# A change to a kernel

A Trainium2 kernel in raw Bass. Each change is traced through the code before it is run; then its result is given, and at the end why.

## The inputs

From the reference program:

~~~python
D_MODEL = 1024
BATCH = 1
SEQ = 256
DEPTH = 1
SB_HEADS = 8
SB_HEAD_DIM = 64
MLA_HEADS = 8
QK_NOPE_DIM = 64
QK_ROPE_DIM = 32
V_HEAD_DIM = 64
Q_LORA_RANK = 256
KV_LORA_RANK = 128
SB_WIDTH = SB_HEADS * SB_HEAD_DIM
MLA_WIDTH = MLA_HEADS * V_HEAD_DIM
D_MIX = SB_WIDTH + MLA_WIDTH
IN_COLS = 3 * SB_WIDTH + Q_LORA_RANK + KV_LORA_RANK + QK_ROPE_DIM
D_FF = 2816
CONV_WIDTH = 3
PLE_DIM = 256
Q_BLOCK = 128
ROPE_THETA = 10000.0
NORM_EPS = 1e-6
MAX_POS_OFFSET = 4096
CHUNK = 64
D_MIX_2 = D_MODEL
C_CONV = D_MIX_2 // 4
CONV_WIDTH_2 = 31
N_HEADS = 8
HEAD_DIM = 64
D_ATT = N_HEADS * HEAD_DIM
D_Q_LAT = 256
D_KV_LAT = 128
IDX_HEADS = 8
IDX_DIM = 64
TOPK_MAX = 256
C_POOL = D_MIX_2 // 4
POOL_WINDOWS = (2, 4, 8, 16)
POOL_GROUP = C_POOL // 4
N_GROUPS = 4
EXPERTS_PER_GROUP = 8
N_EXPERTS = N_GROUPS * EXPERTS_PER_GROUP
D_EXPERT = 512
MOE_BLOCK = 128
EPS = 1e-6
IN_SPLITS = (C_CONV, C_CONV, D_Q_LAT, D_KV_LAT, IDX_HEADS * IDX_DIM, IDX_DIM, IDX_HEADS, C_POOL)
def setup_inputs(seed=0):
    out = dict(first_inputs(seed))
    for name, value in second_inputs(seed + 1).items():
        if name != "x":
            out[name + "_2"] = value
    return out
def setup_inputs(seed=0):
    import zlib
    import numpy as np
    out = dict(_drawn_inputs(seed))
    spreads = {}
    factors = {'conv_b': 6.183,
     'g_ple_gate': 5.526,
     'b_ple_gate': 8.0,
     'norm1_g_2': 8.0,
     'conv_b_2': 52.749,
     'conv_ln_g_2': 8.0,
     'conv_ln_b_2': 50.986,
     'q_norm_g_2': 8.0,
     'kv_norm_g_2': 8.0,
     'w_uq_2': 3.159,
     'w_uk_2': 3.061,
     'pool_scale_2': 5.623,
     'norm2_g_2': 5.33,
     'router_g_b_2': 8.0,
     'router_e_b_2': 8.0}
    for name, (base, spread) in spreads.items():
        noise = np.random.default_rng([zlib.crc32(name.encode()), seed]).standard_normal(out[name].shape)
        drawn = base * np.exp(spread * noise) if base else spread * noise
        out[name] = __import__('jax').numpy.asarray(drawn.astype(out[name].dtype))
    for name, factor in factors.items():
        out[name] = (out[name] * factor).astype(out[name].dtype)
    return out
~~~

## The kernel

This version passes the check below. Parts that the changes do not touch are left out, as marked.

~~~python
import math
import itertools
import concourse.bass as bass
from concourse import mybir
from contextlib import ExitStack
import numpy as np
F32 = mybir.dt.float32
F32R = mybir.dt.float32r
I32 = mybir.dt.int32
ALU = mybir.AluOpType
ACT = mybir.ActivationFunctionType
AX = mybir.AxisListType
S = 256
# ... lines 14 to 32 left out
NCOLS = 0
# ... lines 34 to 36 left out
CONSTS = [("ident", 128), ("ntri", 128), ("ones", 128), ("freq", 1), ("sign", 1), ("rev", 16), ("iota", 32), ("rcount", 512)]
# ... lines 38 to 42 left out
STREAM = ([("win", 1), ("win", 3), ("win", 2), ("wqkv", 0)] + [("modw", j) for j in range(4, 10)] + [("wo", 0), ("wo", 1)]
          + [("wup", j) for j in range(7)] + [("modw", 0)] + [("wup", j) for j in range(7, 11)]
          + [("wdown", 0), ("modw", 1), ("wdown", 1), ("wdown", 2), ("modw", 2), ("wdown", 3), ("modw", 3), ("wdown", 4), ("wdown", 5)]
          + [("wple", 0), ("wgate", 0), ("modw", 10), ("wgate", 1), ("modw", 11)] + [("win2", j) for j in range(4)] + [("wsm2", 0), ("wout2", 0), ("wout2", 1)]
          + [("exps", j) for j in (0, 4, 1, 5, 2, 10, 11, 12, 13, 14, 15, 16)] + [("exps", j) for j in range(19, 96)])
# ... lines 48 to 54 stand in the diff
        self.sem, self.step, self.value, self.final, self.at = sem, step, 0, 0, {}
    def __getitem__(self, key):
        return (self.sem, self.at[key]) if key in self.at or Program.counted else None
# ... lines 58 to 60 left out
    def then_inc(self, signal, *key):
        signal.value += signal.step
        signal.at[key[0] if len(key) == 1 else key] = signal.value
        if self.ins is not None:
            self.ins.then_inc(signal.sem, signal.step)
        return (signal.sem, signal.value)
# ... lines 67 to 70 left out
    def wait_ge(self, *marks):
        for mark in marks:
            if mark is None:
                continue
            sem, value = mark
            if value > self.passed.get(id(sem), 0):
                self.passed[id(sem)] = value
                if self.e is not None:
                    self.e.wait_ge(sem, value)
    def matmul(self, o, l, r, start, stop):
        return Issue(self.e and self.e.matmul(o, l, r, start=start, stop=stop, skip_group_check=True))
    def transpose(self, o, i, ident):
        return Issue(self.e and self.e.transpose(o, i, ident))
    def activation(self, o, i, f, **kw):
        return Issue(self.e and self.e.activation(o, i, f, **kw))
    def copy(self, o, i, scale=1.0):
        return Issue(self.e and self.e.activation(o, i, ACT.Copy, scale=scale))
    def tables(self, name):
        return Issue(self.e and self.e.preload_act_table_set(name))
    def tensor_copy(self, o, i):
        return Issue(self.e and self.e.tensor_copy(o, i))
    def tensor_tensor(self, o, a, b, op):
        return Issue(self.e and self.e.tensor_tensor(o, a, b, op))
# ... lines 94 to 97 left out
    def scalar_tensor_tensor(self, o, a, s, b, op0, op1):
        return Issue(self.e and self.e.scalar_tensor_tensor(out=o, in0=a, scalar=s, in1=b, op0=op0, op1=op1))
# ... lines 100 to 117 left out
def build(nc, A, out):
    with ExitStack() as ctx:
# ... lines 120 to 128 left out
        g_pre_mix, xT = xg[:, 0:8], xg[:, 8:2056]
        with nc.sbuf_tensor("fr_h", [128, 2048], F32R) as fr_h:
            pass
        hT = sb("hT", [128, 2048])
        sq = sb("sq", [128, 2048])
        yT = sb("yT", [128, 2048])
        with nc.sbuf_tensor("fr", [128, 17408], F32R) as fr:
            pass
        ar = sb("ar", [128, 17408])
        cols = sb("cols", [128, NCOLS])
        con = sb("con", [128, NCON])
        flag = sb("flag", [128, 1], I32)
        rb = sb("rb", [128, 2, S])
        sd = sb("sd", [128, 2, S])
        misc = sb("misc", [128, 304])
        ps = ctx.enter_context(nc.psum_tensor("ps", [128, 8, 512], F32))
# ... lines 145 to 151 left out
        pe_mod, act_mod, dve_mod, pool_mod = signals("mod")
        pe_soft, act_soft, dve_soft, pool_soft = signals("soft")
        pe_wo, act_wo, dve_wo, pool_wo = signals("wo")
        pe_joint, act_joint, dve_joint, pool_joint = signals("joint")
        pe_up, act_up, dve_up, pool_up = signals("up")
# ... lines 157 to 172 left out
        def slot(name, j):
            i = PLACE[name, j]
            return ring[:, i * SLOT:(i + 1) * SLOT]
        def loaded(name, j, half=0):
            return ring_in[PLACE[name, j]][name, j, half]
        def col(name, k=0, n=1):
            o = COL[name][0] + k
            return cols[:, o:o + n]
# ... lines 181 to 183 left out
        def tile(buf, k, o=0):
            return buf[:, o + k * S:o + (k + 1) * S]
        def bank(b, lo=0, hi=512):
            return ps[:, b, lo:hi]
        def half(b, m):
            return ps[:, b, m * S:m * S + S]
        def wide(ap, n):
            return ap.rearrange("p (o t) -> p o t", o=1).broadcast_to([128, n, ap.shape[1]])
        def by(ap, n):
            return ap.rearrange("p (n t) -> p n t", t=n)
# ... lines 194 to 199 left out
        ident, ntri, ones = cn("ident"), cn("ntri"), cn("ones")
        eps, nones = misc[:, 0:1], misc[:, 128:256]
# ... lines 202 to 205 left out
        cond, modp, pA, rxo = 15104, 6144, 16384, 17152
        KVU = 2048
        oT, lat = hT, yT
        pos_i = ar[:, 15360:15360 + S].bitcast(I32)
        rx0 = ar[:, rxo:rxo + S]
        x_hi, x_lo = fr[:, qm:qm + 2048], fr_r[:, 0:2048]
        cm = yT[:, 1536:1920]
        cmv = by(cm, 128)[:, 0:3:2, :]
# ... lines 214 to 219 stand in the diff
        part_at.update({("lat", k): (2, 3, 4, 5, 0, 1, 2, 3)[k] for k in range(8)})
        part_at.update({("v", k): (4, 5, 0, 1, 2, 4, 5, 0)[k] for k in range(8)})
# ... lines 222 to 226 left out
        OX, OW = (0, 2048), [4096, 5120] + [7680 + 1024 * k for k in range(6)]
        WO_ORDER = [(0, 0), (0, 1), (0, 2), (0, 3), (1, 0), (1, 1), (1, 2), (1, 3)] + [(n, k) for n in range(2) for k in range(4, 8)]
        def wo_part(n, k):
# ... lines 230 to 236 stand in the diff
            buf, o = (fr, WP + 1024 * (n % 4)) if n % 4 < 2 else (fr_h, 1024 * (n % 4 - 2))
            return buf[:, o:o + 512], buf[:, o + 512:o + 1024]
        def conv_place(j, part_):
            o = 1024 * (j % 2) + 512 * part_
# ... lines 241 to 246 stand in the diff
        pT, eT, brow = 0, 512, 2560
        GX, GW = (4096, 6144), [8192 + 1024 * k for k in range(6)] + [WP, WP + 1024]
        ZB = {(0, 0): 6, (1, 0): 7, (0, 1): 0, (1, 1): 1}
        def gate_part(n, k):
            return slot("wgate", n)[:, 512 * k:512 * k + 512], fr[:, GW[k]:GW[k] + 512], fr[:, GW[k] + 512:GW[k] + 1024]
# ... lines 252 to 256 left out
        ut = misc[:, 128:256]
# ... lines 258 to 276 left out
        sums = ar[:, 768:1024]
# ... lines 278 to 355 left out
        def tensor(pe):
# ... lines 357 to 363 left out
            def idle_products(n, b):
                for _ in range(n):
                    pe.matmul(bank(b, 256, 384), ident, ident, True, True)
            def turned_over(b, r):
                for j in range(2):
                    t = pe.matmul(bank(b, 128 * j, 128 * j + 128), r[:, j:j + 1].broadcast_to([128, 128]), ident, True, True)
                return t
            def mod_half(j, kk, *free):
                mod_slot(j, *free, parts=(kk,))
# ... lines 373 to 381 left out
                if kk:
                    t.then_inc(pe_mod, "slot", j)
# ... lines 384 to 390 stand in the diff
                return pe.matmul(o, pe_l, pe_r, start, stop)
            pe.wait_ge(dve_in["zeros"])
            for _ in range(5):
                pe.matmul(half(7, 0), yT[:, 0:128], yT[:, 0:256], True, True)
# ... lines 395 to 401 left out
            column_sums(0, [(tile(sq, k), act_in["sq", k // 4]) for k in range(8)]).then_inc(pe_in, "sums")
            for k in range(8):
                _, wh, wl = part("k", k)
                for group in ([range(4)] if k < 7 else [range(2), range(2, 4)]):
                    pe.wait_ge(act_in["hi", "k", k], dve_in["x_lo", k])
# ... lines 407 to 413 left out
                if k == 0:
                    pe.wait_ge(act_in["sums"])
                    pe.matmul(half(0, 1), ones, sd[:, 0, :], True, True).then_inc(pe_in, "total")
# ... lines 417 to 451 left out
            for k in range(8):
                _, wh, wl = part("lat", k)
# ... lines 454 to 465 left out
            for k in range(8):
                _, wh, wl = part("v", k)
# ... lines 468 to 553 left out
            pe.wait_ge(act_wo["sums", 0])
            pe.matmul(half(7, 1), ones, sd[:, 0, :], True, True).then_inc(pe_wo, "total", 0)
# ... lines 556 to 565 left out
            def out_products(j, n, ks):
                o = bank(2 * j + n)
                for k in ks:
                    _, wh, wl = wo_part(n, k)
                    xh, xl = (fr[:, x + S * k + 128 * j:x + S * k + 128 * j + 128] for x in OX)
                    pe.wait_ge(act_wo["hi", n, k], act_wo["x_hi", k])
                    pe.matmul(o, xh, wh, k == 0, False)
                    pe.wait_ge(dve_wo["x_lo", k])
                    pe.matmul(o, xl, wh, False, False)
                    pe.wait_ge(pool_wo["lo", n, k] if ("lo", n, k) in POOL_WO else dve_wo["lo", n, k])
                    pe.matmul(o, xh, wl, False, k == 7).then_inc(pe_wo, j, n, k)
            pe.wait_ge(act_soft["mla", "turned", 3])
            for n in range(2):
                for j in range(2):
                    out_products(j, n, range(4))
# ... lines 581 to 586 stand in the diff
                for j in range(2):
                    out_products(j, n, range(4, 8))
            def to_features(name, TB, tokens=(0, 1), apart=False):
                for j in tokens:
                    pe.wait_ge(dve_joint[name, "dg", j], dve_joint[name, "mt", j, 1])
                    for k in range(8):
                        b, o = ((2 + k // 2, 128 * (k % 2)) if j else (k // 4, 128 * k % 512)) if apart else (k // 2, (k % 2) * S + 128 * j)
                        t = pe.matmul(bank(TB[b], o, o + 128), mt[:, 1024 * j + 128 * k:1024 * j + 128 * k + 128],
                                      dg[:, 128 * j:128 * j + 128], True, True)
                        if k % 2:
                            t.then_inc(pe_joint, name, "turn", j, k // 2)
            def token_sums(name, b, *free):
                pe.wait_ge(*free)
                column_sums(b, [(tile(sq, k), act_joint[name, "xsq", k // 2]) for k in range(8)]).then_inc(pe_joint, name, "sums")
            def token_columns(name, b):
                pe.wait_ge(act_joint[name, "sums"])
                for j in range(2):
                    t = pe.matmul(ps[:, b, S + j:S + j + 1], sd[:, 0, 128 * j:128 * j + 128], ones[:, 0:1], True, True)
# ... lines 605 to 641 stand in the diff
                o = bank(DB[j, n])
                pe.wait_ge(dve_down["lo", f, n], pool_up["f_lo", f // 2])
                if f == 0:
                    pe.wait_ge(act_joint["mix", "rroot"], dve_up["h", 7], dve_joint["mix", "x", 3])
                pe.matmul(o, fh, wh, f == 0, False)
                pe.matmul(o, fh, wl, False, False)
                return pe.matmul(o, fl, wh, False, f == 21)
# ... lines 649 to 657 left out
            def embed(j, n, *free):
                pe.wait_ge(loaded("wple", 0), landed["p"]["all"], *free)
                for k in range(2):
                    t = pe.matmul(bank(5 + j), ar[:, pT + k * S + 128 * j:pT + k * S + 128 * j + 128],
                                  slot("wple", 0)[:, k * 1024 + 512 * n:k * 1024 + 512 * n + 512], k == 0, k == 1)
                t.then_inc(pe_gate, "e", j, n)
            def gate(j, n, k):
                _, wh, wl = gate_part(n, k)
                xh, xl = (fr[:, o + S * k + 128 * j:o + S * k + 128 * j + 128] for o in GX)
                o = bank(ZB[j, n])
                pe.wait_ge((pool_gate if ("lo", n, k) in POOL_GATE else dve_gate)["lo", n, k], dve_gate["x_lo", k])
# ... lines 669 to 681 stand in the diff
                    gate(j, 0, k)
                if k == 4:
                    token_sums("ffn", 3, dve_joint["ffn", "x", 7])
                    token_columns("ffn", 3)
# ... lines 686 to 688 left out
            pe.wait_ge(act_joint["ffn", "rroot"], dve_gate["z", 0, 0], dve_gate["z", 1, 0], act_gate["e", 0, 1])
            to_features("ple", (2, 3, 6, 7, 0, 1), (0,), apart=True)
            mod_half(10, 1)
            idle_products(6, 5)
            to_features("ple", (2, 3, 6, 7, 0, 1), (1,), apart=True)
            mod_half(11, 0)
            token_sums("ple", 2, dve_joint["ple", "x", 1])
# ... lines 696 to 698 left out
            pe.wait_ge(dve_joint["ple", "rrecip"], dve_joint["ple", "x", 3])
            turned_over(3, misc[:, 126:128]).then_inc(pe_joint, "ple", "over")
            idle_products(4, 5)
            pe.wait_ge(loaded("win2", 0), dve_gate["z", 0, 1], dve_gate["z", 1, 1])
            def second_products(o, j, k, c, p, start):
                _, wh, wl = second_part(j, k)
# ... lines 705 to 1019 left out
        def scalar(act):
            def row_root(o, i, dim):
                return act.activation(o, i, ACT.Sqrt, bias=eps, scale=1.0 / dim)
# ... lines 1023 to 1031 left out
                    act.copy(tile(x_hi, k), tile(hT, k)).then_inc(act_in, "x_hi", k)
# ... lines 1033 to 1118 left out
            def turned(kind, i, p):
# ... lines 1120 to 1130 left out
                act.copy(tile(fr, k, OX[0]), tile(hT, k)).then_inc(act_wo, "x_hi", k)
# ... lines 1132 to 1144 left out
            scale = 96 ** -0.5
# ... lines 1146 to 1173 left out
            def weight_rounded(n, src, signal, *key):
                act.copy(weight_place(n)[0], src).then_inc(signal, *key)
            def up_rounded(j, k):
                act.wait_ge(loaded("wup", j), pe_up[(8 * j + k - 4) // 8, (k - 4) % 8] if 8 * j + k > 3 else None)
                weight_rounded(8 * j + k, slot("wup", j)[:, 512 * k:512 * k + 512], act_up, "hi", j, k)
            def token_square(name, j, n, src):
                i = 2 * j + n
                act.activation(sq[:, 512 * i:512 * i + 512], src, ACT.Square, accum_out=partial[:, i:i + 1]).then_inc(act_joint, name, "sq", j, n)
            def token_root(name, j):
                act.wait_ge(dve_joint[name, "total", j])
                row_root(fac[:, 2 + j:3 + j], fac[:, j:j + 1], 1024).then_inc(act_joint, name, "root", j)
            def x_squares(name):
                for i in range(4):
                    act.wait_ge(dve_joint[name, "x", 2 * i + 1])
                    act.activation(sq[:, i * 512:(i + 1) * 512], xT[:, i * 512:(i + 1) * 512], ACT.Square).then_inc(act_joint, name, "xsq", i)
            def joint_row(name, b, c):
                act.wait_ge(pe_joint[name, "sums"])
                act.copy(sd[:, 0, :], half(b, 0)).then_inc(act_joint, name, "sums")
                act.wait_ge(pe_joint[name, "cols"])
                row_root(misc[:, c:c + 2], ps[:, b, S:S + 2], 32 * 1024).then_inc(act_joint, name, "rroot")
            up_rounded(0, 0)
            up_rounded(0, 1)
            for n in range(2):
                for j in range(2):
                    act.wait_ge(pe_wo[j, n, 7])
                    token_square("mix", j, n, bank(2 * j + n))
                    if n:
# ... lines 1201 to 1216 stand in the diff
                    conv_base(j, 0)
                elif step == 3:
                    conv_base(j, 1)
                elif step == 5:
                    act.wait_ge(dve_up["conv", j, 0])
                    act.activation(conv_place(j, 0), conv_place(j, 0), ACT.Gelu_apprx_tanh).then_inc(act_up, "gelu", j)
# ... lines 1223 to 1235 stand in the diff
                act.wait_ge(loaded("wdown", f // 4), pe_up[10, 4 + i] if i < 4 else pe_down[DOWN_ORDER[i - 4]])
                weight_rounded(i, down_src(f, n), act_down, "hi", f, n)
                if i > 1 and i % 2 == 0:
                    conv_step(10, i // 2)
                if (f, n) == (8, 1):
                    act.activation(misc[:, 2:3], eps, ACT.Sqrt).then_inc(act_down, "tables")
# ... lines 1242 to 1255 left out
            def gate_input(k):
                act.wait_ge(dve_joint["ffn", "x", k])
                act.copy(tile(fr, k, GX[0]), tile(xT, k), col("g_ple_gate", k)).then_inc(act_gate, "x_hi", k)
# ... lines 1259 to 1383 left out
                act.activation(tile(sq, k % 4) if k else sums, tile(xT, k), ACT.Square).then_inc(act_out2, "xsq", k)
# ... lines 1385 to 1401 left out
            def row(i, o):
# ... lines 1403 to 1433 left out
        def vector(dve):
            def rest(signal, name, k, ready):
                src, hi, lo = part(name, k)
                dve.wait_ge(ready)
                dve.tensor_tensor(lo, src, hi.bitcast(F32), ALU.subtract).then_inc(signal, "lo", name, k)
# ... lines 1439 to 1446 left out
                    dve.tensor_tensor(tile(x_lo, k), tile(hT, k), tile(x_hi, k).bitcast(F32), ALU.subtract).then_inc(dve_in, "x_lo", k)
# ... lines 1448 to 1531 left out
            for i in range(4):
# ... lines 1533 to 1535 left out
                dve.tensor_tensor(x1, by(ps[R, b, :], S), cb, ALU.mult).then_inc(dve_lat, "q_cos", i)
                dve.wait_ge(dve_lat["qm", i - 1] if i else None)
                t = dve.tensor_tensor(x2, by(ps[RS, b, :], S), sb_, ALU.mult).then_inc(dve_lat, "q_sin", i)
# ... lines 1539 to 1543 left out
            def maxima(kind, i, s, mask, scale):
# ... lines 1545 to 1551 left out
                dve.tensor_scalar(m[:, 4:8], m[:, 0:4], -scale, None, ALU.mult).then_inc(dve_soft, kind, "max", i)
# ... lines 1553 to 1560 left out
                        dve.tensor_scalar(x, x, m[:, 12 + c:13 + c], None, ALU.mult).then_inc(dve_soft, kind, "shares", i)
            def mod_sum(s):
                j = (6, 8, 10)[s]
# ... lines 1564 to 1570 stand in the diff
                dve.tensor_tensor(o, turned, mb, ALU.add).then_inc(dve_mod, "mod", s)
            def out_rest(n, k):
                src, hi, lo = wo_part(n, k)
                dve.wait_ge(act_wo["hi", n, k])
                dve.tensor_tensor(lo, src, hi.bitcast(F32), ALU.subtract).then_inc(dve_wo, "lo", n, k)
            def out_input(k):
                hi, lo = (tile(fr, k, o) for o in OX)
                dve.wait_ge(act_wo["x_hi", k])
                dve.tensor_tensor(lo, tile(hT, k), hi.bitcast(F32), ALU.subtract).then_inc(dve_wo, "x_lo", k)
            def group_factor(g):
                dve.wait_ge(act_wo["root", g])
                dve.reciprocal(rb[:, g, :], sd[:, g, :]).then_inc(dve_wo, "r", g)
            def group_norm(k):
                g = k // 4
                dve.wait_ge(dve_wo["r", g], act_stick["osq", 1] if g == 0 else act_wo["osq", 1])
                dve.scalar_tensor_tensor(tile(hT, k), tile(hT, k), col("g_grp", k), rb[:, g, :], ALU.mult, ALU.mult).then_inc(dve_wo, "norm", k)
            mla_s, mla_mask, scale = (yT[:, 0:768], yT[:, 768:1536]), wide(cm, 2), 96 ** -0.5
# ... lines 1588 to 1592 left out
            maxima("mla", 2, mla_s[0], mla_mask, scale)
            mod_sum(0)
            maxima("mla", 3, mla_s[1], mla_mask, scale)
# ... lines 1596 to 1601 left out
            out_input(0)
            out_rest(0, 1)
            for k in range(1, 4):
# ... lines 1605 to 1613 stand in the diff
            for k in range(4, 8):
                out_rest(0, k)
            out_rest(1, 4)
            out_rest(1, 6)
            def token_copy(name, j, n, src, *free):
                i = 2 * j + n
                dve.wait_ge(act_joint[name, "sq", j, n], *free)
                dve.tensor_copy(mt[:, 512 * i:512 * i + 512], src).then_inc(dve_joint, name, "mt", j, n)
            def token_total(name, j):
                dve.wait_ge(act_joint[name, "sq", j, 1])
                dve.tensor_tensor(fac[:, j:j + 1], partial[:, 2 * j:2 * j + 1], partial[:, 2 * j + 1:2 * j + 2], ALU.add).then_inc(
                    dve_joint, name, "total", j)
            def token_diagonal(name, j):
                dve.wait_ge(act_joint[name, "root", j])
                t = dve.reciprocal(fac[:, 4 + j:5 + j], fac[:, 2 + j:3 + j]).then_inc(dve_joint, name, "recip", j)
                dve.wait_ge(t)
                dve.tensor_scalar(dg[:, 128 * j:128 * j + 128], ident, fac[:, 4 + j:5 + j], None, ALU.mult).then_inc(dve_joint, name, "dg", j)
# ... lines 1631 to 1637 left out
            def add_turned(name, k, b, gain):
                x = tile(xT, k)
                dve.wait_ge(pe_joint[name, "turn", 0, k // 2], pe_joint[name, "turn", 1, k // 2])
                dve.scalar_tensor_tensor(x, half(b, k % 2), gain, x, ALU.mult, ALU.add).then_inc(dve_joint, name, "x", k)
            def joint_row(name, c):
# ... lines 1643 to 1661 stand in the diff
                if i > 0:
                    dve.wait_ge(dve_mod["column", i - 1])
                t = dve.products_sum(sq[:, 1024:2048], slot("modw", j)[:, o:o + 1024], sq[:, 0:1024], mod[:, i:i + 1]).then_inc(dve_mod, "column", i)
                if i == 15:
                    dve.wait_ge(t)
                    dve.tensor_tensor(mod[:, 0:16], mod[:, 0:16], col("mod_b", 0, 16), ALU.add).then_inc(dve_mod, "first")
            DOWN_COLUMNS = range(7, 41, 3)
# ... lines 1669 to 1675 stand in the diff
            def conv_step(j, step):
                if step == 2:
                    conv_tap(j, 0, 1)
                elif step == 3:
                    conv_tap(j, 0, 2)
                elif step == 4:
# ... lines 1682 to 1695 stand in the diff
                hi, lo = weight_place(i)
                dve.wait_ge(act_down["hi", f, n])
                dve.tensor_tensor(lo, down_src(f, n), hi.bitcast(F32), ALU.subtract).then_inc(dve_down, "lo", f, n)
                if i in DOWN_COLUMNS:
                    mod_column(4 + DOWN_COLUMNS.index(i))
                if i > 3 and i % 2 == 0:
                    conv_step(10, i // 2)
            tokens_leave("ffn", DB, pool_up["f_lo", 10])
            def gate_input(k):
                hi, lo = (tile(fr, k, o) for o in GX)
                dve.wait_ge(act_gate["x_hi", k])
                dve.scalar_tensor_tensor(lo, tile(xT, k), col("g_ple_gate", k), hi.bitcast(F32), ALU.mult, ALU.subtract).then_inc(dve_gate, "x_lo", k)
# ... lines 1708 to 1712 left out
            for k in range(0, 8, 2):
# ... lines 1714 to 1717 left out
                dve.tensor_tensor(lo, src, hi.bitcast(F32), ALU.subtract).then_inc(dve_gate, "lo", 1, k)
            def add_turned_tokens(j, k):
                x = tile(xT, k)[:, 128 * j:128 * j + 128]
                b, o = ((6, 7, 0, 1)[k // 2], 128 * (k % 2)) if j else ((2, 3)[k // 4], 128 * (k % 4))
                dve.wait_ge(pe_joint["ple", "turn", j, k // 2 if j else k // 2 | 1])
                dve.scalar_tensor_tensor(x, bank(b, o, o + 128), col("g_post_ple", k), x, ALU.mult, ALU.add).then_inc(
# ... lines 1724 to 1746 left out
                dve.tensor_tensor(lo, src, hi.bitcast(F32), ALU.subtract).then_inc(dve_in2, "lo", j, k)
# ... lines 1748 to 1771 left out
                    dve.tensor_tensor(lo, src, hi.bitcast(F32), ALU.subtract).then_inc(dve_in2, "lo", 2)
# ... lines 1773 to 1847 left out
            dve.tensor_tensor(sums, sums, tile(sq, 3), ALU.add).then_inc(dve_out2, "squares")
# ... lines 1849 to 1914 left out
            t = dve.tensor_tensor(denom, denom, gs, ALU.mult).then_inc(dve_route, "both")
# ... lines 1916 to 1959 left out
        def gpsimd(pool):
# ... lines 1961 to 1963 left out
            def spread_cond(i, t, *free):
# ... lines 1965 to 1968 left out
                return pool.tensor_copy(by(c, 32)[:, :, 0], silu_c).then_inc(pool_mod, "cond", i)
# ... lines 1970 to 1987 left out
            def rest(signal, key, src, hi, lo, t, ready):
                pool.wait_ge(t, ready)
                return pool.tensor_tensor(lo, src, hi.bitcast(F32), ALU.subtract).then_inc(signal, *key)
            for n, k in ((0, 2), (1, 5), (1, 7)):
                t = rest(pool_wo, ("lo", n, k), *wo_part(n, k), t, act_wo["hi", n, k])
            def conv_step(j, step, t):
                g, v = conv_place(j, 0), conv_place(j, 1)
                if step == 6:
                    pool.wait_ge(t, act_up["gelu", j], dve_up["conv", j, 1])
                    t = pool.tensor_tensor(g, g, v, ALU.mult).then_inc(pool_up, "f", j)
                elif step == 7:
# ... lines 1999 to 2010 stand in the diff
            t = spread_cond(1, t, pe_down[21, 1, 1])
            for n, ks in ((0, range(8)), (1, range(1, 8, 2))):
                for k in ks:
                    t = rest(pool_gate, ("lo", n, k), *gate_part(n, k), t, act_gate["hi", n, k])
            pool.wait_ge(t, dve_joint["ple", "x", 7])
            t = pool.tensor_tensor(ut, ones, ntri, ALU.add).then_inc(pool_conv, "ut")
            t = pool.memset(upad[:, :, 0:30], 0.0).then_inc(pool_conv, "pad")
            pool.wait_ge(t)
            t = pool.memset(by(ar[:, p2:pu + 544], 272)[:, :, 0:16], 0.0).then_inc(pool_conv, "zero")
# ... lines 2020 to 2024 left out
            pool.wait_ge(t, dve_mod["mod", 2])
# ... lines 2026 to 2028 left out
            t = pool.tensor_tensor(by(cvec, S), by(cvec, S), wide(mu, 2), ALU.subtract).then_inc(pool_conv, "d")
# ... lines 2030 to 2052 left out
                t = pool.tensor_tensor(sums, sums, tile(sq, k % 4), ALU.add).then_inc(pool_out2, "squares", k)
# ... lines 2054 to 2058 left out
        def used(name, j, half=1):
# ... lines 2060 to 2074 left out
        def sync(sp):
# ... lines 2076 to 2082 left out
            def ring_load(name, j):
                n = {("win", 3): 3584, ("wqkv", 0): 3072, ("wdown", 5): 2048, ("wple", 0): 2048, ("win2", 3): 2048,
                     ("wsm2", 0): 3104}.get((name, j), SLOT)
                if name == "exps" and j in (12, 13, 14):
                    for h in range(2):
                        sp.wait_ge(*used(*BEFORE[name, j], h))
# ... lines 2089 to 2091 left out
                if (name, j) == ("modw", 5):
                    sp.wait_ge(pe_in["q", 7])
                elif (name, j) in BEFORE:
                    sp.wait_ge(*used(*BEFORE[name, j]))
                if (name, j) == ("win", 1):
                    n = 2048
                    sp.dma_start(slot(name, j)[:, 0:n], A[name][j][:, 0:n]).then_inc(ring_in[PLACE[name, j]], name, j, 0)
                    sp.dma_start(slot(name, j)[:, n:SLOT], A[name][j][:, n:SLOT]).then_inc(landed["k4"], "all")
                    return
                sp.dma_start(slot(name, j)[:, 0:n], A[name][j][:, 0:n]).then_inc(ring_in[PLACE[name, j]], name, j, 0)
            def more_load(j, name, *free, places=(0, 8)):
                lo = 0
                sp.wait_ge(*free)
                for i, o in enumerate(more[j]):
                    n = o.shape[1]
                    if places[0] <= i < places[1]:
                        sp.dma_start(o, A["exps"][j][:, lo:lo + n]).then_inc(landed[name], "all")
                    lo += n
            for name, j in STREAM[:-2]:
                if (name, j) == ("wple", 0):
                    sp.wait_ge(pe_up[10, 7])
                    sp.dma_start(ar[:, pT:pT + 512], A["pT"]).then_inc(landed["p"], "all")
                    sp.dma_start(ar[:, brow:brow + 1024], A["brow"]).then_inc(landed["brow"], "all")
                ring_load(name, j)
# ... lines 2116 to 2122 stand in the diff
                elif (name, j) == ("exps", 2):
                    more_load(8, "more8", dve_in2["mask"], pool_conv["pm"], places=(0, 2))
# ... lines 2125 to 2133 left out
            sp.wait_ge(*used(*BEFORE["exps", j]))
            for i, lo, n in ((2, 0, 2048), (3, 2048, 2048), (4, 4096, 2048), (5, 6144, 1024), (6, 7168, 1024)):
                if i == 4:
                    j = 12 * END + 11
                    sp.wait_ge(*used(*BEFORE["exps", j]))
                o, lo = last_place(i), lo % SLOT
                sp.dma_start(ring[:, o:o + n], A["exps"][j][:, lo:lo + n]).then_inc(landed[f"last{i - 2}"], "all")
            for j in range(2):
                sp.wait_ge(act_end["out", j], dve_end["out", j])
                sp.dma_start(out[:, 1024 * j:1024 * j + 1024], sq[:, 1024 * j:1024 * j + 1024]).then_inc(stored, "out", j)
# ... lines 2144 to 2241 left out
                dve.tensor_scalar(over_row(ex), gTt, con[0:32, o:o + 1], None, ALU.mult).then_inc(over_dve, "row", ex)
# ... lines 2243 to 2282 left out
        for main, over in engines:
# ... lines 2284 to 2360 left out
        for half in range(2):
# ... lines 2362 to 2400 left out
        lo = 64 * (g % 2)
# ... lines 2402 to 2430 left out
~~~

## The check

Each version is built for the chip and then run in the instruction-level simulator with its race detector on. The run must end, and the outputs must be finite and agree with the reference within bounds. A version can fail by a data race, a semaphore race, a deadlock, NaN or inf, wrong values, a read of memory that it has not written, or a refusal by the build. The simulator fills memory that was never written with NaN and refuses most reads of bytes that still belong to an earlier tile.

## Change 1, to the kernel above

~~~diff
--- before.py
+++ after.py
@@ -48,7 +48,7 @@
 PLACE = dict(zip(STREAM, itertools.chain((1, 2, 3, 4, 5), itertools.cycle((0, 1, 2, 3, 6, 4, 5)))))
 BEFORE = {x: y for i, x in enumerate(STREAM) for y in [z for z in STREAM[:i] if PLACE[z] == PLACE[x]][-1:]}
 POOL_WO = {("lo", 0, 2), ("lo", 1, 5), ("lo", 1, 7)}
-POOL_UP = {("lo", 0, k) for k in (0, 1, 2, 3, 5, 7)} | {("lo", j, k) for j in range(1, 11) for k in (3, 7)}
+POOL_UP = {("lo", 0, k) for k in range(4)} | {("lo", 1, k) for k in range(3)} | {("lo", j, k) for j in range(1, 11) for k in (3, 7)}
 POOL_GATE = {("lo", 0, k) for k in range(8)} | {("lo", 1, k) for k in range(1, 8, 2)}
 class Signal:
     def __init__(self, sem, step=1):
@@ -214,6 +214,7 @@
         rcol, silu_c, mod, small = misc[:, 4:6], misc[:, 8:16], misc[:, 256:304], misc[:, 16:48]
         R, R2, RS = slice(64, 96), slice(64, 128), slice(96, 128)
         OB = (6, 7)
+        TOTAL_BANK = (5, 4, 5)
         part_place = [fr[:, vm:vm + 1024], fr_r[:, 2048:3072], fr_r[:, 3072:4096], fr[:, wT:wT + 1024], fr[:, vS:vS + 1024],
                       fr[:, 15360:16384]]
         part_at = {("k", k): (0, 1, 2, 3, 4, 5, 0, 1)[k] for k in range(8)}
@@ -230,7 +231,8 @@
             o = OW[WO_ORDER.index((n, k)) % 8]
             return slot("wo", n)[:, 512 * k:512 * k + 512], fr[:, o:o + 512], fr[:, o + 512:o + 1024]
         XH, XL, FH, FL, WP = 0, 2048, 4096, 9728, 15360
-        FB = (0, 1, 4, 5)
+        RH, RL = 11264, 13312
+        FB = (4, 5, 0, 1)
         DB = {(0, 0): 2, (0, 1): 3, (1, 0): 6, (1, 1): 7}
         partial, fac, mt, dg = misc[:, 56:60], misc[:, 72:78], yT, rb[:, 0, :]
         def weight_place(n):
@@ -241,6 +243,8 @@
             return yT[:, o:o + 512]
         def up_bank(j, part_):
             return FB[(2 * j + part_) % 4]
+        def up_out(j, part_):
+            return bank(up_bank(j, part_)) if j else ar[:, RH + 512 * part_:RH + 512 * part_ + 512]
         DOWN_ORDER = [(f, n) for f in range(20) for n in range(2)] + [(f, n) for n in range(2) for f in (20, 21)]
         def down_src(f, n):
             return slot("wdown", f // 4)[:, (f % 4) * 1024 + 512 * n:(f % 4) * 1024 + 512 * n + 512]
@@ -384,7 +388,7 @@
             def mod_total(s, *free):
                 pe.wait_ge(dve_mod["sum", s], *free)
                 for c in range(4):
-                    t = pe.matmul(ps[:, 5, 4 * c:4 * c + 4], ar[:, modp + 128 * c:modp + 128 * c + 128], ident[:, 0:128:32], True, True)
+                    t = pe.matmul(ps[:, TOTAL_BANK[s], 4 * c:4 * c + 4], ar[:, modp + 128 * c:modp + 128 * c + 128], ident[:, 0:128:32], True, True)
                 t.then_inc(pe_mod, "total", s)
             def three_products(o, wh, wl, xh, xl, p, start, stop):
                 pe_l, pe_r = (wl if p == 2 else wh), (xl if p == 1 else xh)
@@ -581,6 +585,7 @@
                     if (j, n) == (0, 0):
                         pe.wait_ge(dve_mod["mod", 0])
                         column_sums(5, [(tile(sq, k), act_wo["osq", k // 2]) for k in range(4)]).then_inc(pe_wo, "sums", 1)
+                        mod_total(1)
                         pe.wait_ge(act_wo["sums", 1])
                         pe.matmul(half(5, 1), ones, sd[:, 1, :], True, True).then_inc(pe_wo, "total", 1)
             for n in range(2):
@@ -605,37 +610,40 @@
                 t.then_inc(pe_joint, name, "cols")
             pe.wait_ge(act_wo["o", 1])
             to_features("mix", (6, 7, 0, 1))
-            pe.wait_ge(act_wo["root", 1])
-            idle_products(1, 5)
-            token_sums("mix", 2, dve_joint["mix", "mt", 1, 0])
-            idle_products(1, 5)
-            token_columns("mix", 2)
-            idle_products(2, 5)
-            pe.wait_ge(dve_joint["mix", "rrecip"])
-            turned_over(3, misc[:, 118:120]).then_inc(pe_joint, "mix", "over")
-            mod_total(1, act_wo["root", 1])
+            def mix_columns():
+                pe.wait_ge(pool_joint["mix", "squares", 3])
+                for j in range(2):
+                    for m in range(2):
+                        o = 256 * m + 128 * j
+                        t = pe.matmul(ps[:, 2, S + j:S + j + 1], sq[:, o:o + 128], ones[:, 0:1], j == 0 and m == 0, m == 1)
+                t.then_inc(pe_joint, "mix", "cols")
             for j in range(11):
                 for k in range(8):
                     wh, wl = weight_place(8 * j + k)
                     pe.wait_ge((pool_up if ("lo", j, k) in POOL_UP else dve_up)["lo", j, k])
-                    if j == 0:
-                        pe.wait_ge(act_up["x_hi", k])
+                    xh, xl = (tile(fr, k, o) for o in ((XH, XL) if j else (RH, RL)))
+                    if j < 2:
+                        pe.wait_ge(act_up["x_hi" if j else "raw_hi", k])
                     for m in range(4):
                         if k == 0 and m % 2 == 0:
-                            pe.wait_ge(dve_up["conv", j - 2, m // 2] if j > 1 else
-                                       (dve_mod["mod", 1] if m // 2 else dve_mod["sum", 1]) if j else dve_joint["mix", "x", 7])
+                            pe.wait_ge(*((dve_up["conv", j - 2, m // 2],) if j > 2 else (dve_up["raw", m // 2],) if j == 2 else
+                                         (dve_joint["mix", "x", 7],) if j else (dve_mod["mod", 1], act_wo["root", 1])))
                         o, c = half(up_bank(j, m // 2), m % 2), slice(128 * m, 128 * m + 128)
-                        xh, xl = tile(fr, k, XH), tile(fr, k, XL)
                         pe.matmul(o, wh[:, c], xh, k == 0 and m % 2 == 0, False)
-                        if j:
+                        if j > 1:
                             pe.matmul(o, wh[:, c], xl, False, False)
-                        t = pe.matmul(o, wl[:, c], xh, False, j > 0 and k == 7)
-                    if j == 0:
-                        pe.wait_ge(dve_up["x_lo", k])
+                        t = pe.matmul(o, wl[:, c], xh, False, j > 1 and k == 7)
+                    if j < 2:
+                        pe.wait_ge(dve_up["x_lo" if j else "raw_lo", k])
                         for m in range(4):
                             o, c = half(up_bank(j, m // 2), m % 2), slice(128 * m, 128 * m + 128)
-                            t = pe.matmul(o, wh[:, c], tile(fr, k, XL), False, k == 7)
+                            t = pe.matmul(o, wh[:, c], xl, False, k == 7)
                     t.then_inc(pe_up, j, k)
+                    if (j, k) == (0, 5):
+                        mix_columns()
+                    if (j, k) == (0, 6):
+                        pe.wait_ge(dve_joint["mix", "rrecip"])
+                        turned_over(3, misc[:, 118:120]).then_inc(pe_joint, "mix", "over")
             def down(f, j, n):
                 wh, wl = weight_place(DOWN_ORDER.index((f, n)))
                 fh, fl = (fr[:, o + S * f + 128 * j:o + S * f + 128 * j + 128] for o in (FH, FL))
@@ -669,13 +677,12 @@
                 pe.matmul(o, xh, wh, k == 0, False)
                 pe.matmul(o, xl, wh, False, False)
                 pe.matmul(o, xh, wl, False, k == 7).then_inc(pe_gate, j, n, k)
-            embed(0, 0, dve_up["conv", 9, 1])
-            pe.wait_ge(dve_up["conv", 10, 1])
+            embed(0, 0, dve_up["conv", 10, 1])
             to_features("ffn", (0, 1, 2, 3))
             embed(1, 0, dve_joint["ffn", "mt", 1, 0])
             embed(0, 1, act_gate["e", 0, 0])
             embed(1, 1, act_gate["e", 1, 0])
-            mod_half(10, 0, dve_up["conv", 9, 1])
+            mod_half(10, 0)
             pe.wait_ge(act_gate["e", 1, 1], dve_joint["ffn", "mt", 1, 1])
             for k in range(8):
                 for j in range(2):
@@ -1201,16 +1208,29 @@
                         token_root("mix", j)
             up_rounded(0, 2)
             up_rounded(0, 3)
-            x_squares("mix")
-            joint_row("mix", 2, 116)
-            for k in range(8):
+            def raw_input(k):
+                act.wait_ge(dve_joint["mix", "x", k])
+                act.copy(tile(fr, k, RH), tile(xT, k), col("g_pre_ffn", k)).then_inc(act_up, "raw_hi", k)
+            def normed_input(k):
                 act.wait_ge(dve_up["h", k])
                 act.copy(tile(fr, k, XH), tile(yT, k)).then_inc(act_up, "x_hi", k)
+            for i in range(4):
+                raw_input(2 * i)
+                raw_input(2 * i + 1)
+                act.activation(sq[:, i * 512:(i + 1) * 512], xT[:, i * 512:(i + 1) * 512], ACT.Square).then_inc(act_joint, "mix", "xsq", i)
+                if i:
+                    up_rounded(0, 3 + i)
+            up_rounded(0, 7)
+            up_rounded(1, 0)
+            act.wait_ge(pe_joint["mix", "cols"])
+            row_root(misc[:, 116:118], ps[:, 2, S:S + 2], 1024).then_inc(act_joint, "mix", "rroot")
+            up_rounded(1, 1)
             def conv_base(j, p):
-                act.wait_ge(pe_up[j, 7], pool_up["f_lo", j - 2] if j > 1 else dve_up["x_lo", 7])
+                act.wait_ge(pool_up["f_lo", j - 2] if j > 1 else None, pe_up[j, 7] if j else dve_up["raw", p],
+                            dve_up["x_lo", 7 if j else 2 * p + 1])
                 for i in range(2):
                     f = 2 * j + i + 22 * p
-                    act.activation(conv_place(j, p)[:, S * i:S * i + S], half(up_bank(j, p), i), ACT.Identity, scale=col("conv_w", 88 + f),
+                    act.activation(conv_place(j, p)[:, S * i:S * i + S], up_out(j, p)[:, S * i:S * i + S], ACT.Identity, scale=col("conv_w", 88 + f),
                                    bias=col("conv_b", f)).then_inc(act_up, "base", j, p, i)
             def conv_step(j, step):
                 if step == 1:
@@ -1223,13 +1243,29 @@
                 elif step == 7:
                     act.wait_ge(pool_up["f", j])
                     act.copy(fr[:, FH + 512 * j:FH + 512 * j + 512], conv_place(j, 0)).then_inc(act_up, "f_hi", j)
-            for j in range(11):
+            normed_input(0)
+            up_rounded(1, 2)
+            normed_input(1)
+            normed_input(2)
+            up_rounded(1, 3)
+            conv_base(0, 0)
+            normed_input(3)
+            up_rounded(1, 4)
+            normed_input(4)
+            conv_base(0, 1)
+            up_rounded(1, 5)
+            normed_input(5)
+            normed_input(6)
+            up_rounded(1, 6)
+            normed_input(7)
+            up_rounded(1, 7)
+            for j in range(2, 11):
                 for k in range(8):
-                    if j or k > 3:
-                        up_rounded(j, k)
-                    if j:
-                        conv_step(j - 1, k)
-                if j == 0:
+                    up_rounded(j, k)
+                    if j == 2 and k in (2, 5):
+                        conv_step(0, 5 if k == 2 else 7)
+                    conv_step(j - 1, k)
+                if j == 3:
                     act.wait_ge(landed["crow"]["all"])
                     act.activation(sq[:, 0:1024], sq[:, 0:1024], ACT.Silu).then_inc(act_mod, "crow")
             for i, (f, n) in enumerate(DOWN_ORDER):
@@ -1564,7 +1600,7 @@
                 dve.wait_ge(pe_mod["slot", j], pe_mod["slot", j + 1], pe_mod["total", s - 1] if s else None)
                 dve.tensor_copy(ar[:, modp:modp + 512], bank(4 if s else 5)).then_inc(dve_mod, "sum", s)
             def mod_total(s):
-                turned = ps[:, 5, 0:16].rearrange("p (c q) -> p q c", q=4)
+                turned = ps[:, TOTAL_BANK[s], 0:16].rearrange("p (c q) -> p q c", q=4)
                 o = (mod[:, 32:48] if s else mod[:, 16:32]).rearrange("p (q c) -> p q c", c=4)
                 mb = o if s == 2 else col("mod_b", 16 * s + 16, 16).rearrange("p (q c) -> p q c", c=4)
                 dve.wait_ge(pe_mod["total", s], dve_mod["mod", 1] if s == 2 else None)
@@ -1605,9 +1641,11 @@
                 out_input(k)
             out_rest(0, 3)
             mod_total(0)
+            mod_sum(1)
             for k in range(4):
                 out_rest(1, k)
             group_factor(1)
+            mod_total(1)
             for k in range(4, 8):
                 group_norm(k)
                 out_input(k)
@@ -1643,19 +1681,34 @@
                 dve.wait_ge(act_joint[name, "rroot"])
                 dve.reciprocal(misc[:, c + 2:c + 4], misc[:, c:c + 2]).then_inc(dve_joint, name, "rrecip")
             tokens_leave("mix", {(j, n): 2 * j + n for j in range(2) for n in range(2)})
-            for k in range(8):
-                add_turned("mix", k, (6, 7, 0, 1)[k // 2], col("g_post_mix", k))
-            joint_row("mix", 116)
-            mod_sum(1)
+            def raw_rest(k):
+                dve.wait_ge(act_up["raw_hi", k])
+                dve.scalar_tensor_tensor(tile(fr, k, RL), tile(xT, k), col("g_pre_ffn", k), tile(fr, k, RH).bitcast(F32),
+                                         ALU.mult, ALU.subtract).then_inc(dve_up, "raw_lo", k)
+            def raw_out(p):
+                dve.wait_ge(pe_up[0, 7], dve_joint["mix", "row"])
+                dve.tensor_tensor(by(up_out(0, p), S), by(bank(up_bank(0, p)), S), wide(rb[:, 1, :], 2), ALU.mult).then_inc(dve_up, "raw", p)
+            def normed(k):
+                dve.wait_ge(dve_joint["mix", "row"])
+                dve.scalar_tensor_tensor(tile(yT, k), tile(xT, k), col("g_pre_ffn", k), rb[:, 1, :], ALU.mult, ALU.mult).then_inc(dve_up, "h", k)
+            def normed_rest(k):
+                dve.wait_ge(act_up["x_hi", k])
+                dve.tensor_tensor(tile(fr, k, XL), tile(yT, k), tile(fr, k, XH).bitcast(F32), ALU.subtract).then_inc(dve_up, "x_lo", k)
+            def up_rest(j, k):
+                if ("lo", j, k) not in POOL_UP:
+                    hi, lo = weight_place(8 * j + k)
+                    dve.wait_ge(act_up["hi", j, k])
+                    dve.tensor_tensor(lo, slot("wup", j)[:, 512 * k:512 * k + 512], hi.bitcast(F32), ALU.subtract).then_inc(dve_up, "lo", j, k)
             for k in range(9):
                 if k < 8:
-                    dve.wait_ge(pe_joint["mix", "over"])
-                    dve.scalar_tensor_tensor(tile(yT, k), tile(xT, k), col("g_pre_ffn", k), half(3, 0), ALU.mult, ALU.mult).then_inc(dve_up, "h", k)
+                    add_turned("mix", k, (6, 7, 0, 1)[k // 2], col("g_post_mix", k))
                 if k:
-                    dve.wait_ge(act_up["x_hi", k - 1])
-                    dve.tensor_tensor(tile(fr, k - 1, XL), tile(yT, k - 1), tile(fr, k - 1, XH).bitcast(F32), ALU.subtract).then_inc(
-                        dve_up, "x_lo", k - 1)
-            mod_total(1)
+                    raw_rest(k - 1)
+                if k == 6:
+                    up_rest(0, 4)
+            for k in range(5, 8):
+                up_rest(0, k)
+            joint_row("mix", 116)
             def mod_column(i):
                 j, o = i // 4, 1024 * (i % 4)
                 dve.wait_ge(loaded("modw", j), act_mod["crow"])
@@ -1669,7 +1722,7 @@
             def conv_tap(j, p, d):
                 for i in range(2):
                     f = 2 * j + i + 22 * p
-                    y, u = conv_place(j, p)[:, S * i:S * i + S], half(up_bank(j, p), i)
+                    y, u = conv_place(j, p)[:, S * i:S * i + S], up_out(j, p)[:, S * i:S * i + S]
                     dve.wait_ge(act_up["base", j, p, 1] if d == 1 else dve_up["tap", j, p, i])
                     dve.scalar_tensor_tensor(y[:, d:S], u[:, 0:S - d], col("conv_w", 44 * (2 - d) + f), y[:, d:S], ALU.mult, ALU.add).then_inc(
                         dve_up, *(("tap", j, p, i) if d == 1 else ("conv", j, p)))
@@ -1682,14 +1735,24 @@
                     conv_tap(j, 1, 1)
                 elif step == 5:
                     conv_tap(j, 1, 2)
-            for j in range(11):
+            dve.wait_ge(pe_joint["mix", "over"])
+            dve.tensor_copy(rb[:, 1, :], half(3, 0)).then_inc(dve_joint, "mix", "row")
+            normed(0)
+            for k in range(1, 9):
+                if k < 8:
+                    normed(k)
+                normed_rest(k - 1)
+                if k in (2, 3):
+                    raw_out(k - 2)
+                if k in (4, 5, 6):
+                    up_rest(1, k)
+            for j in range(2, 11):
                 for k in range(8):
-                    if ("lo", j, k) not in POOL_UP:
-                        hi, lo = weight_place(8 * j + k)
-                        dve.wait_ge(act_up["hi", j, k])
-                        dve.tensor_tensor(lo, slot("wup", j)[:, 512 * k:512 * k + 512], hi.bitcast(F32), ALU.subtract).then_inc(dve_up, "lo", j, k)
-                    if j:
-                        conv_step(j - 1, k)
+                    up_rest(j, k)
+                    if j == 2 and k < 3:
+                        for d in ((1, 2), (1,), (2,))[k]:
+                            conv_tap(0, int(k > 0), d)
+                    conv_step(j - 1, k)
                     if j > 6 and k == 1:
                         mod_column(j - 7)
             for i, (f, n) in enumerate(DOWN_ORDER):
@@ -1999,12 +2062,19 @@
                     hi, lo = (fr[:, o + 512 * j:o + 512 * j + 512] for o in (FH, FL))
                     t = rest(pool_up, ("f_lo", j), g, hi, lo, t, act_up["f_hi", j])
                 return t
-            for j in range(11):
+            for k in range(4):
+                t = rest(pool_up, ("lo", 0, k), slot("wup", 0)[:, 512 * k:512 * k + 512], *weight_place(k), t, act_up["hi", 0, k])
+            for i in range(1, 4):
+                pool.wait_ge(t, act_joint["mix", "xsq", i])
+                t = pool.tensor_tensor(sq[:, 0:512], sq[:, 0:512], sq[:, 512 * i:512 * i + 512], ALU.add).then_inc(pool_joint, "mix", "squares", i)
+            for j in range(1, 11):
                 for k in range(8):
                     if ("lo", j, k) in POOL_UP:
                         t = rest(pool_up, ("lo", j, k), slot("wup", j)[:, 512 * k:512 * k + 512], *weight_place(8 * j + k), t,
                                  act_up["hi", j, k])
-                    if j:
+                    if j > 1:
+                        if j == 2 and k in (4, 6):
+                            t = conv_step(0, 6 if k == 4 else 7, t)
                         t = conv_step(j - 1, k, t)
             for step in (6, 7):
                 t = conv_step(10, step, t)
@@ -2116,7 +2186,7 @@
                 if (name, j) == ("wqkv", 0):
                     sp.dma_start(con[:, rco:rco + 512], A["con"][:, rco:rco + 512]).then_inc(landed["rcount"], "all")
                 if (name, j) == ("wup", 2):
-                    sp.wait_ge(pe_joint["mix", "sums"])
+                    sp.wait_ge(pe_joint["mix", "cols"])
                     sp.dma_start(sq[:, 0:1024], A["crow"]).then_inc(landed["crow"], "all")
                 if (name, j) == ("exps", 5):
                     more_load(3, "more3", pe_conv["qu", 1], dve_in2["glu"])
~~~

### Trace

1. Hunks in order.
- `POOL_UP`: GpSimd takes `lo` (0,0..3), (1,0..3), (1,7).
- `TOTAL_BANK`: total 1 goes to bank 4.
- `RH, RL` = 11264, 13312 in `fr`; `FB` = (4,5,0,1).
- `up_out`: for j=0, `ar[11264:12288]`.
- PE `mod_total` bank; `mod_total(1)` moved into the `wo` loop.
- PE: `mix_columns` (bank 2), raw operands for j=0, new bank waits, `turned_over` inside j=0.
- PE: `embed(0,0)` waits `conv` (10,1); `mod_half(10,0)` loses its wait.
- ACT: `raw_input`, `normed_input`, squares, root over 1024, new `conv_base` waits, new order, Silu at j=3.
- DVE: `mod_sum(1)`, `mod_total(1)` earlier; `raw_rest`, `raw_out`, `normed`, `rb[:,1,:]`, taps through `up_out`.
- GpSimd: sums of squares into `sq[0:512]`, late steps for j=0.
- SP: the `crow` load waits `cols`.

2. Does the early mod total collide? DVE `mod_sum(1)` reads bank 4 and writes `ar[6144:6656]` after `pe_mod["total", 0]`; that range lies in the gap between `OW` 5120+1024 and 7680. PE writes bank 4 columns 0:16 after `dve_mod["sum", 1]`; DVE reads after `total` 1. No cycle: PE waits `mod` 0, then `sum` 1, and DVE issues both before `group_factor(1)`. Where PE issues slots 8 and 9 is in lines left out; `STREAM` loads `modw` 9 before `wo` 0.

3. Who held RH and RL? `fr` is released and `ar` has the same shape, so both name the same bytes. `OW` reaches 13824, across RH. `raw_input(k)` waits `dve_joint["mix","x",k]`, which waited the PE `turn` marks, issued after every `out_products` matmul. The Trainium skill, "TensorE: Matmul & The Clock Gate", states that matmuls start and end in program order, so the weight parts are read by then. RL tile 7 is 15104:15360, where `cond` starts; its PE readers for slots 8, 9 finished before `sum` 1, and `spread_cond(1, ...)` comes after `pe_down`. Both tiles are written as `fr` and read as `fr`.

4. `raw_out(p)` overwrites RH tiles 0..3 under the name `ar`. It waits `pe_up[0, 7]`, which covers PE's reads and, through `raw_lo` 7, the DVE reads in `raw_rest`. Readers: `conv_base(0,p)` waits `dve_up["raw", p]`; taps wait `base`. Both read as `ar`. The next writer is `f_lo` 3 at 9728+1536 = 11264, behind `conv` (3,1) on DVE and `f_hi` 3 on ACT, both counted after all j=0 reads.

5. Up banks by hand. j=0: 4,5, waits `mod` 1 (DVE read of 4) and `act_wo["root", 1]` (bank 5). j=1: 0,1, waits `x` 7, the last `add_turned` read. j=2: 4,5, waits `raw` p. j=3: 0,1, waits `conv` (1,p). j=9: 18%4=2, banks 0,1. j=10: 4,5. Afterwards `embed(0,0)` writes bank 5 behind `conv` (10,1), a DVE count that also covers `conv` 9 for `to_features("ffn")` and `conv` (10,0) for bank 4. The dropped waits are implied by that one line.

6. `mix_columns` writes `ps[:, 2, 256:258]`. The removed `token_sums` waited `mt` (1,0). `to_features` still waits `mt` (1,1), which frees bank 3; the order inside `tokens_leave` is left out, though ACT squares n=0 before n=1. Flags: only (j=0,m=0) starts. The Trainium skill, "PSUM — Partial Sum Buffer", states that a start clears the bits of the whole bank and that a later matmul overwrites where the bit is clear; column 257 is therefore overwritten at m=0 and summed at m=1. The open groups in banks 4,5 are untouched. `down` still waits `rroot` (bank 2) and `h` 7, which follows the `row` copy from bank 3.

7. Values. `sq[0:512]` holds the sum over i of tiles 2i and 2i+1; `o = 256*m + 128*j` picks tile parity m, tokens 128j. Against `ones[:, 0:1]` this sums 128 partitions × 8 tiles = 1024 squares once each, so the divisor 1024 is right here, whatever `column_sums` repeated for the old 32×1024. For j=0 the product of W with x·g is scaled per token by `wide(rb[:,1,:], 2)` on a [128,2,256] view, equal to normalising first. `raw_out` has one PSUM input; GpSimd touches SBUF only; `raw_input` is an ACT Copy with a [128,1] scale into `fr`.

8. `sq` ordering. Squares follow `raw_input(2i+1)`, which waited `x` 2i+1. GpSimd waits `t` and `xsq` i, and `xsq` 1 covers 0. The `crow` DMA waits `cols`, behind `squares` 3. Silu after j=3 precedes `mod_column` at j=7 through `act_mod["crow"]`.

9. Deadlock in j=0? `up_rounded(0,4)` needs `pe_up[0,0]`: `lo` (0,0), `raw_hi` 0, `raw_lo` 0, all issued earlier. DVE `up_rest(0,4)` at k=6 needs only that; `x` 7 follows and releases `raw_input(7)`. ACT passes (0,5),(0,6),(0,7),(1,0) on `pe_up[0,1..4]`, then waits `cols`. That needs `lo` (0,5), on DVE after `raw_rest(7)`, and `squares` 3. Then `rroot`, `rrecip`, `over`, `row`. DVE `up_rest(0,7)` precedes `joint_row` and needs `hi` (0,7), issued before the `cols` wait. The chain runs through.

10. j=1. `conv_base(0,0)` needs `raw` 0 and `x_lo` 1: DVE k=2, with `x_hi` 1 done and `pe_up[0,7]` free. `up_rest(1,4)` needs `hi` (1,4), hence `pe_up[1,0]`, which needs `x_lo` 0. `conv_base(0,1)` needs `x_lo` 3, issued before `up_rest(1,4)`. `up_rest(1,6)` follows `normed(6)`, as `normed_input(6)` requires. `lo` (1,k): GpSimd 0,1,2,3,7, DVE 4,5,6; all eight have a writer. `conv_place(0,p)` covers `yT` tiles 2p, 2p+1, released by `x_lo` 2p+1; j=1 covers tiles 4..7 and waits `x_lo` 7.

11. j=2. DVE taps (0,0) at k=0 release gelu 0 at ACT k=2; taps (0,1) end at k=2. GpSimd k=4 forms `f` 0, needing nothing later than ACT k=2. ACT k=5 writes `f_hi` 0, then gelu 1. GpSimd k=6 does `f_lo` 0 and `f` 1; k=7 does `lo` (2,7), then `f_lo` 1 after `f_hi` 1, where ACT needs `pe_up[2,3]` and `f` 1. `conv_base(2,0)` waits `f_lo` 0 before reusing `yT[0:512]`.

12. `rb[:,1,:]` was last read by `group_norm`, far up the chain to `over`; `normed` waits `row`, which also puts its `yT` writes after PE's reads of `mt`. SP stalls at `cols` after loading `wup` 2, and `cols` needs only `wup` 0. The body of `used` is left out.

13. No printed line yields a fault. The riskiest new access is `raw_out` writing `ar[11264:12288]` over operands PE has just read, closed by `dve.wait_ge(pe_up[0, 7], dve_joint["mix", "row"])`. The remaining doubt lies in `used`, `tokens_leave` and the placing of slots 8 and 9. The version is expected to pass.

Verdict before the run: it passes the check (chance of passing: 82 in 100).

### Result

The version passed the check. It also gave the right result on a Trainium2 chip.

## Why change 1 passed

A near version failed with a data race:

~~~text
PsumBankConflict: PSUM bank conflict (core 0): Activation READ(ps) and the earlier DVE READ(ps) both use PSUM bank 3, partitions 0-31, and nothing orders them: the earlier instruction is DVE instruction #199 and engine Activation is only synchronized with DVE instructions through #197.
[cut]
~~~

From that version to this one:

~~~diff
--- before.py
+++ after.py
@@ -1226,6 +1226,4 @@
             row_root(misc[:, 116:118], ps[:, 2, S:S + 2], 1024).then_inc(act_joint, "mix", "rroot")
             up_rounded(1, 1)
-            act.wait_ge(pe_joint["mix", "over"])
-            act.copy(rb[:, 1, :], half(3, 0)).then_inc(act_joint, "mix", "row")
             def conv_base(j, p):
                 act.wait_ge(pool_up["f_lo", j - 2] if j > 1 else None, pe_up[j, 7] if j else dve_up["raw", p],
@@ -1689,9 +1687,9 @@
                                          ALU.mult, ALU.subtract).then_inc(dve_up, "raw_lo", k)
             def raw_out(p):
-                dve.wait_ge(pe_up[0, 7], act_joint["mix", "row"])
+                dve.wait_ge(pe_up[0, 7], dve_joint["mix", "row"])
                 dve.tensor_tensor(by(up_out(0, p), S), by(bank(up_bank(0, p)), S), wide(rb[:, 1, :], 2), ALU.mult).then_inc(dve_up, "raw", p)
             def normed(k):
-                dve.wait_ge(pe_joint["mix", "over"])
-                dve.scalar_tensor_tensor(tile(yT, k), tile(xT, k), col("g_pre_ffn", k), half(3, 0), ALU.mult, ALU.mult).then_inc(dve_up, "h", k)
+                dve.wait_ge(dve_joint["mix", "row"])
+                dve.scalar_tensor_tensor(tile(yT, k), tile(xT, k), col("g_pre_ffn", k), rb[:, 1, :], ALU.mult, ALU.mult).then_inc(dve_up, "h", k)
             def normed_rest(k):
                 dve.wait_ge(act_up["x_hi", k])
@@ -1738,4 +1736,6 @@
                 elif step == 5:
                     conv_tap(j, 1, 2)
+            dve.wait_ge(pe_joint["mix", "over"])
+            dve.tensor_copy(rb[:, 1, :], half(3, 0)).then_inc(dve_joint, "mix", "row")
             normed(0)
             for k in range(1, 9):
~~~

The weak place is PSUM bank 3, where `turned_over(3, misc[:, 118:120])` leaves the norm row that both `normed` and `raw_out` need. The Trainium skill, "PSUM — Partial Sum Buffer", states that two engines on one bank and quadrant at once collide, reads against reads included; the message applies the same rule.

In the printed lines, one instruction reads the bank between `over` and `down`: `dve.tensor_copy(rb[:, 1, :], half(3, 0))`, behind `pe_joint["mix", "over"]`. `normed` and `raw_out` wait `dve_joint["mix", "row"]` and take the row from SBUF; the PSUM that `raw_out` reads is banks 4 and 5. `down` waits `dve_up["h", 7]` before writing the bank again.

In the near version `act.copy(rb[:, 1, :], half(3, 0))` and `normed`, with `half(3, 0)` as operand, each waited only on `over`, so nothing ordered the copy against `normed(0)` and `normed(1)`; `normed(2)` and later follow `normed_rest(0)`, which waits `x_hi` 0, issued by ScalarE after the copy. The message names an Activation read and DVE read #199 on bank 3, with Activation synchronized through #197 only; that copy is the only printed ScalarE read of bank 3 between `over` and `down`, and the repair removes it, so these are that copy and `normed(0)` or `normed(1)`. The original kernel also had VectorE read `half(3, 0)` behind `over` alone, protected by having no printed ScalarE reader there. Moving only one of the two reads: not run.

The trace in hindsight. The forecast was right. Steps 4 to 6 and 9 to 11 decided it. Steps 6 and 12 ordered the `row` copy against `down` and `normed`, but never asked how many engines read bank 3; step 13 ranked `raw_out` first instead.

Step 11 is false in "needing nothing later than ACT k=2": GpSimd first does `lo` (2,3), which waits `act_up["hi", 2, 3]`, ACT k=3. That still precedes k=5, so no cycle forms.

Steps 2, 3 (`cond` readers, `fr` and `ar` sharing bytes), 5 (bank of `mod_half`), 6 (`tokens_leave`) and 12 (`used`) rested on left-out lines or inference. The pass settles those for the checker; the chip run gave right values.

To carry over. When a change gives a PSUM result a second consumer, list every engine that reads that bank and quadrant and check that a wait orders them, since waiting on the same producer does not order two readers.
